# A change to a kernel

A Trainium2 kernel in raw Bass. Each change is traced through the code before it is run; then its result is given, and at the end why.

## The inputs

From the reference program:

~~~python
D_MODEL = 1024
BATCH = 1
SEQ = 128
DEPTH = 4
DEC_BATCH = 1
DEC_SEQ = 128
PAST_LEN = 128
GRID_W = 64
N_MIXERS = 3
N_A = (DEPTH + 2) // 3
N_B = (DEPTH + 1) // 3
N_C = DEPTH // 3
NORM_EPS = 1e-6
D_FF = 256 * ((8 * D_MODEL // 3 + 255) // 256)
FFN_CONV = 3
ML_D_IN = 2 * D_MODEL
ML_HEADS = 4
ML_DK = ML_D_IN // (2 * ML_HEADS)
ML_DV = ML_D_IN // ML_HEADS
ML_CONV = 3
ML_CHUNK = 128
HEAD_DIM = 64
SWA_HEADS = D_MODEL // HEAD_DIM
SWA_KV = SWA_HEADS // 4
SWA_WINDOW = 128
Q_BLOCK = 128
ROPE_BASE = 10000.0
NA_HEADS = D_MODEL // HEAD_DIM
NA_KH = 8
NA_KW = 16
NEG_INF = -1e30
kernel_name = 'hybrid_mlstm_swa_natten_diffusion_step'
~~~

The reference program's inputs, by name, type and shape:

~~~text
x_prompt: float32 [1, 128, 1024]
x_sample: float32 [1, 128, 1024]
state_mlstm_C: float32 [1, 2, 2, 4, 256, 512]
state_mlstm_n: float32 [1, 2, 2, 4, 256]
state_mlstm_m: float32 [1, 2, 2, 4]
cache_swa_k: float32 [1, 1, 4, 128, 64]
cache_swa_v: float32 [1, 1, 4, 128, 64]
cache_na_k: float32 [1, 1, 16, 128, 64]
cache_na_v: float32 [1, 1, 16, 128, 64]
c: float32 [1, 1024]
c_ctx: float32 [1024]
ada_w: float32 [4, 1024, 6144]
ada_b: float32 [4, 6144]
norm_w: float32 [4, 2, 1024]
final_norm_w: float32 [1024]
ffn_w_up: float32 [4, 1024, 5632]
ffn_conv_w: float32 [4, 3, 5632]
ffn_conv_b: float32 [4, 5632]
ffn_w_down: float32 [4, 2816, 1024]
ml_w_up: float32 [2, 1024, 4096]
ml_conv_w: float32 [2, 3, 2048]
ml_conv_b: float32 [2, 2048]
ml_w_qk: float32 [2, 2048, 2048]
ml_w_v: float32 [2, 2048, 2048]
ml_w_gate: float32 [2, 2048, 16]
ml_b_gate: float32 [2, 16]
ml_norm_w: float32 [2, 2048]
ml_skip: float32 [2, 2048]
ml_w_down: float32 [2, 2048, 1024]
swa_w_qkv: float32 [1, 1024, 1536]
swa_sink: float32 [1, 16]
swa_w_o: float32 [1, 1024, 1024]
na_w_qkv: float32 [1, 1024, 3072]
na_rpb: float32 [1, 16, 15, 31]
na_w_o: float32 [1, 1024, 1024]
~~~

## The kernel

This version passes the check below. Parts that the changes do not touch are left out, as marked.

~~~python
import math
import numpy as np
import concourse.bass as bass
import concourse.mybir as mybir
F32 = mybir.dt.float32
F32R = mybir.dt.float32r
ALU = mybir.AluOpType
ACT = mybir.ActivationFunctionType
AX_X = mybir.AxisListType.X
P = 128
D = 1024
DEPTH = 4
T = 128
NS = 2
TOK = NS * T
KD = D // P
DFF = 2816
FB = 2 * DFF // P
NJ = DFF // 256
DIN = 2 * D
KI = DIN // P
MH = 4
DK = DIN // (2 * MH)
DV = DIN // MH
HD = 64
NH = D // HD
# ... lines 27 to 29 left out
TILE = 2048
HALF = TILE // 2
RAW = 4
# ... lines 33 to 40 left out
MOD_SOURCE = [0, 1, 2, 5, 3, 4]
_SMALL = [("ident", 128), ("mask_f", 128), ("mask_b", 128), ("na_mask", 128), ("ones", 1), ("cos", 64),
          ("sin", 64), ("ffn_conv_w", DEPTH * 3 * FB), ("ffn_conv_b", DEPTH * FB), ("norm_w", DEPTH * 2 * KD),
          ("ml_conv_w", 2 * 3 * KI), ("ml_conv_b", 2 * KI), ("ml_norm_w", 2 * KI), ("ml_skip", 2 * KI),
          ("n0", 2 * 16), ("m0", 2), ("b_gate", 2), ("sink", NH), ("final_w", KD), ("cond", 2 * KD), ("ada_c", 2 * KD)]
# ... lines 46 to 51 left out
NORM_FILL = {0: (0, 0, 2), **{q: (1, 1, 3) for q in range(1, 2 * DEPTH - 1)}, 1: (0, 1, 4)}
CONV_FILL = {0: 3, 3: 2}
V_FILL = 1
HEAD_FILL = {0: [2, 3, 3, 2], 3: [0, 0, 0, 0]}
# ... lines 56 to 62 stand in the diff
    adas = iter([("ada", i, g) for i in range(DEPTH) for g in range(ADA_TILES)
                 if (i, g // ADA_PHASE) != (COLUMN_LAYER, 1)])
    def fill(count):
        order.extend(next(adas) for _ in range(count))
    def stage(tiles, q):
        order.append(tiles[0])
        fill(sum(NORM_FILL.get(q, NO_FILL)))
        order.extend(tiles[1:])
    fill(ADA_PHASE)
    for i in range(DEPTH):
        if MIXER[i] == "mlstm":
            stage([("ml_x", i, t) for t in range(8)], 2 * i)
            qk = [("ml_qk", i, g, k) for g in range(8) for k in range(2)]
            order.append(qk[0])
            fill(CONV_FILL[i])
            order += qk[1:]
            order += [("ml_v", i, 0, t) for t in range(8)]
            fill(V_FILL)
            order += [("ml_v", i, 1, t) for t in range(8)]
            z = [("ml_z", i, t) for t in range(8)]
            order += [z[0], ("ml_C", i, 0)]
            for h in range(MH):
                order.append(z[max(1, 2 * h)])
                fill(HEAD_FILL[i][h])
                if h:
                    order.append(z[2 * h + 1])
                if h + 1 < MH:
                    order.append(("ml_C", i, h + 1))
            order += [("ml_down", i, t) for t in range(8)]
        else:
            o = [("o", i, t) for t in range(4)]
            if MIXER[i] == "swa":
# ... lines 95 to 97 left out
                order.append(o[0])
                fill(7)
                order.append(o[1])
                fill(3)
            else:
# ... lines 103 to 105 left out
                order += halves[7:11]
                fill(1)
                order += [halves[11], o[0]]
                fill(7)
                order.append(o[1])
                fill(2)
            order += o[2:]
        up = [("ffn_up", i, j + half) for j in range(NJ) for half in (0, NJ)]
        stage(up[:4], 2 * i + 1)
        for j in range(2, NJ):
# ... lines 116 to 134 stand in the diff
    return w[k0 * P:(k0 + nk) * P, c0:c0 + nc].reshape(nk, P, nc).transpose(1, 0, 2).reshape(P, nk * nc)
def unit(u, nk):
    if nk == KD and u < 4 * nk:
        half, rest = divmod(u, 2 * nk)
        pair, rest = divmod(rest, nk)
        return pair, half * nk // 2 + rest // 2, rest % 2
    pair, rest = divmod(u, 2 * nk)
# ... lines 142 to 144 left out
def units(w, t):
    out = []
    for u in range(16 * t, 16 * t + 16):
        pair, k, rest = unit(u, w.shape[0] // P)
        o = 2 * pair + rest
        out.append(w[k * P:(k + 1) * P, o * P:(o + 1) * P])
    return np.concatenate(out, 1)
def host_tile(tile, w):
    kind, i = tile[0], tile[1]
    j = ML_INDEX.get(i, 0)
    if kind == "ada":
# ... lines 156 to 164 stand in the diff
        return chunked(w["ml_w_up"][j], 0, 8, DIN + 256 * tile[2], 256)
    if kind == "ml_qk":
        return chunked(w["ml_w_qk"][j], 8 * tile[3], 8, 256 * tile[2], 256)
    if kind == "ml_v":
        return chunked(w["ml_w_v"][j], 2 * tile[3], 2, 1024 * tile[2], 1024)
    if kind == "ml_C":
        c = w["state_mlstm_C"][0, j, :, tile[2]]
        return c.reshape(2, 2, P, DV).transpose(2, 0, 1, 3).reshape(P, TILE)
    if kind == "ml_down":
        return units(w["ml_w_down"][j], tile[2])
    if kind == "q":
        return chunked(w["swa_w_qkv"][0], 4 * tile[3], 4, 512 * tile[2], 512)
    if kind == "kv":
        return chunked(w["swa_w_qkv"][0], 4 * tile[2], 4, 1024, 512)
    if kind == "qkv":
        return chunked(w["na_w_qkv"][0], 4 * tile[4], 4, 1024 * tile[2] + 512 * tile[3], 512)
    if kind == "o":
        return units(w["swa_w_o" if MIXER[i] == "swa" else "na_w_o"][0], tile[2])
    if kind == "ffn_up":
# ... lines 184 to 186 left out
def columns(v):
    return np.asarray(v).reshape(-1, P).T
def host_arrays(w):
    f = np.float32
    stream = np.empty((NT, P, TILE), f)
    for n, tile in enumerate(ORDER):
        stream[n] = host_tile(tile, w)
    small = np.zeros((P, NSMALL), f)
    def put(name, a, rows=P):
        a = np.asarray(a, f)
        small[:rows, COL[name]:COL[name] + a.shape[1]] = a
    r = np.arange(P)
    put("ident", np.eye(P))
    put("mask_f", np.where(r[:, None] <= r[None, :], 0.0, NEG))
    put("mask_b", np.where(r[:, None] >= r[None, :], 0.0, NEG))
    col = r % 64
    start = np.clip(col - 8, 0, 64 - 16)
    ok = (col[None, :] >= start[:, None]) & (col[None, :] < start[:, None] + 16)
    put("na_mask", np.where(ok, 0.0, NEG))
    put("ones", np.ones((P, 1)))
    inv = np.power(f(10000.0), -np.arange(16, dtype=f) / f(16))
    ang = np.stack([(r // 64).astype(f)[:, None] * inv, col.astype(f)[:, None] * inv], 1)
    cos, sin = np.cos(ang), np.sin(ang)
    put("cos", np.stack([cos, cos], 2).reshape(P, 64))
    put("sin", np.stack([-sin, sin], 2).reshape(P, 64))
# ... lines 212 to 219 left out
    for j in range(2):
        small[0:MH, COL["m0"] + j] = w["state_mlstm_m"][0, j, 0]
        small[32:32 + MH, COL["m0"] + j] = w["state_mlstm_m"][0, j, 1]
        small[0:16, COL["b_gate"] + j] = w["ml_b_gate"][j]
    put("final_w", columns(w["final_norm_w"]))
    put("sink", np.broadcast_to(w["swa_sink"][0][HEAD_ORDER], (P, NH)))
    put("cond", np.stack([columns(w["c_ctx"]), columns(w["c"][0])], 2).reshape(P, 2 * KD))
    put("ada_c", np.concatenate([columns(w["ada_b"][COLUMN_LAYER].reshape(6, D)[v]) for v in MOD_SOURCE[2:4]], 1))
    ada_b = np.zeros((DEPTH, 4, 32, 3, ADA_N), f)
    ada_b[:, :, 0:NS] = w["ada_b"].reshape(DEPTH, 6, D)[:, MOD_SOURCE].reshape(DEPTH, 3, 4, 1, ADA_N).transpose(0, 2, 3, 1, 4)
    dq = np.arange(T)
    dr = (dq // 64)[None, :] - (dq // 64)[:, None] + 7
    dc = np.clip((dq % 64)[None, :] - (dq % 64)[:, None], -15, 15) + 15
# ... lines 233 to 238 stand in the diff
        "ada_b": ada_b.reshape(DEPTH, P, 3 * ADA_N),
        "w_gate": np.stack([chunked(w["ml_w_gate"][j], 0, KI, 0, 16) for j in range(2)]),
        "rpb": np.ascontiguousarray(rpb.transpose(1, 0, 2)).reshape(T, NH * T),
        "swa_cache": np.concatenate([np.repeat(w[n][0, 0].transpose(1, 0, 2), 2, axis=1).reshape(T, 2 * KV * HD)
                                     for n in ("cache_swa_k", "cache_swa_v")], 1),
        "na_cache": np.concatenate([w["cache_na_k"][0, 0].transpose(1, 0, 2).reshape(T, D),
                                    w["cache_na_v"][0, 0].transpose(1, 0, 2).reshape(T, D)], 1),
    }
OUTPUTS = [("y_prompt", (1, T, D)), ("y_sample", (1, T, D)), ("new_C", (1, 2, 2, MH, DK, DV)),
           ("new_n", (1, 2, 2, MH, DK)), ("new_m", (1, 2, 2, MH)),
           ("swa_k", (1, 1, KV, T, HD)), ("swa_v", (1, 1, KV, T, HD)),
           ("na_k", (1, 1, NH, T, HD)), ("na_v", (1, 1, NH, T, HD))]
def build(nc, io):
    base = (nc.sbuf_base + 63) // 64 * 64
    KB = 1024
    def sb(name, cols, dt, at, rows=P):
        return nc.alloc_sbuf_tensor_at(name, [rows, cols], dt, offset=base + at)
    raw = [sb(f"raw{r}", TILE, F32, 8 * KB * r) for r in range(RAW)]
    spl_hi = [sb(f"spl_hi{r}", HALF, F32R, 32 * KB + 4 * KB * r) for r in range(SPL)]
    spl_lo = [sb(f"spl_lo{r}", HALF, F32R, 48 * KB + 4 * KB * r) for r in range(SPL)]
    x = sb("x", KD * TOK, F32, 64 * KB)
    H = sb("H", 2 * KD * TOK, F32R, 72 * KB)
    rA, rB, rX, rT, rW = 88 * KB, 120 * KB, 152 * KB, 168 * KB, 184 * KB
# ... lines 262 to 264 left out
    B = sb("B", 2 * KI * TOK, F32R, rB)
# ... lines 266 to 268 left out
    v = sb("v", NS * DIN, F32, rB)
    ST = sb("ST", MH * TOK, F32, rB + 16 * KB)
    knat = sb("knat", D, F32, rB + 20 * KB)
    c_stage = sb("c_stage", TILE, F32, rB + 24 * KB)
    PT = ST
    stage_a = [rT + 8 * KB, rB + 24 * KB]
    E, Pw, Em, den = ([sb(f"{name}{b}", 2 * TOK, F32, stage_a[b] + 2 * KB * o) for b in range(2)]
                      for o, name in enumerate(("E", "Pw", "Em", "den")))
# ... lines 277 to 279 left out
    kw += [kw[0], sb("kw3", 2 * DK, F32, rB + 16 * KB)]
    hn = sb("hn", NS * DV, F32, rW + 4 * KB)
    xa = sb("xa", KD * TOK, F32, rT)
# ... lines 283 to 287 left out
    wg_lo = sb("wg_lo", KI * 16, F32R, rT + 2 * KB)
    Q = sb("Q", KD * TOK, F32, rT)
    K = sb("K", KD * TOK, F32, rT + 8 * KB)
    t1 = [sb(f"t1_{b}", 2 * TOK, F32, rW + 2 * KB * b) for b in range(2)]
# ... lines 292 to 297 stand in the diff
    wide = [sb(f"wide{b}", 2 * T, F32, rW + 4 * KB + KB * b) for b in range(2)]
    rows_out = nc.dram_tensor("rows_out", (2, 36, 2 * TOK + T), F32, kind="Internal").ap()
    tg, tv, sg, gt = ([sb(f"{name}{b}", 2 * TOK, F32, rX + 4 * KB * o + 2 * KB * b) for b in range(2)]
                      for o, name in enumerate(("tg", "tv", "sg", "gt")))
    up = [sb(f"up{b}", 2 * TOK, F32, rW + 2 * KB * b) for b in range(3)]
    G = sb("G", 4 * NJ * TOK, F32R, rA)
    qrow = sb("qrow", NS * D, F32, rA)
    krow = sb("krow", NS * D, F32, rA + 8 * KB)
    vrow = sb("vrow", NS * D, F32, rA + 16 * KB)
    rope_t = sb("rope_t", 512, F32, rA + 28 * KB)
    rope_u = sb("rope_u", 512, F32, rA + 30 * KB)
    qT = sb("qT", KD * TOK, F32, rB)
    kT = sb("kT", KD * 3 * T, F32, rB + 8 * KB)
    cache = sb("cache", 2 * D, F32, rB + 20 * KB)
    Ea = [sb("Ea0", 4 * T, F32, rA + 24 * KB), sb("Ea1", 4 * TOK, F32, rB + 28 * KB)]
    Sa = sb("Sa", 4 * TOK, F32, rX)
    PTa = [sb("PTa0", 4 * T, F32, rT + 8 * KB), sb("PTa1", 4 * TOK, F32, rX + 4 * KB)]
    O_hi = sb("O_hi", KD * TOK, F32R, rW)
    O_lo = sb("O_lo", KD * TOK, F32R, rA)
    bias = sb("bias", NH * T, F32, rX + 8 * KB)
    yrow = sb("yrow", NS * D, F32, rA + 8 * KB)
    at = 192 * KB
    def small_sb(name, cols, dt=F32, rows=P):
        nonlocal at
        t = sb(name, cols, dt, at, rows)
        at += (cols * 4 + 63) // 64 * 64
# ... lines 324 to 327 left out
    coef_a = small_sb("coef_a", KD * NS)
    coef_b = small_sb("coef_b", KD * NS)
    coef_g = [small_sb(f"coef_g{v}", KD * NS) for v in range(2)]
    cond = small_sb("cond", KD * NS)
    cond_wide = small_sb("cond_wide", KD * ADA_M)
# ... lines 333 to 338 left out
    dots = small_sb("dots", 2 * KD * NS)
# ... lines 340 to 345 left out
    last_e = small_sb("last_e", 2 * MH)
# ... lines 347 to 353 left out
    assert base + at <= nc.sbuf_usable_end, (base, at)
# ... lines 355 to 363 left out
    def v3(ap, b):
        return ap.rearrange("p (a b) -> p a b", b=b)
    def halves(u):
        return UPS[u % 3][:, :].rearrange("p (b e t) -> p b e t", e=2, t=TOK)
# ... lines 368 to 374 stand in the diff
        wg_landed wg_hi_done wg_done gates_mm g16_done rows_landed row_dve row_act c_mm
        qk_evac qk_sum st_mm st_evac v_evac_a v_evac_d
        rows_kept bc_even bc_odd arg_done e_done em_done qs_done p_done den_mm den_done qs2_done qs_hi_done qs_lo_done pt_done var_done
        root_done hn_done ht_mm hc_done kw_done cn_mm cn_evac n_mm n_evac c_landed n_landed m_done m_landed
        z_silu z_mul z_hi z_lo
        up_hi up_sum tg_done cg_half cg_done tv_done cv_half cv_done sg_done gt_done ghi_done glo_done
        cache_landed bias_landed row_a row_d row_k row_v roped tq_mm tq_a tq_d tk_mm tk_a tk_d kv_landed
        s_mm nm_done exp_done esink_in esink_done rsum_done pn_done pt_mm pt_a pt_d o_mm o_hi o_lo
# ... lines 383 to 388 stand in the diff
        if n >= len(MAIN):
            return
        r = POS[MAIN[n]]
        landed(act, r)
        for h in halves:
# ... lines 394 to 396 left out
            act.activation(spl_hi[m % SPL][:, :], raw[r % RAW][:, h * HALF:(h + 1) * HALF],
                           ACT.Copy).then_inc(S["hi_done"], 1)
    def split_lo(dve, n, halves=(0, 1)):
        if n >= len(MAIN):
            return
        r = POS[MAIN[n]]
        for h in halves:
            m = 2 * n + h
            dve.wait_ge(S["hi_done"], m + 1)
            dve.tensor_tensor(spl_lo[m % SPL][:, :], raw[r % RAW][:, h * HALF:(h + 1) * HALF],
# ... lines 407 to 419 left out
    def state_queries(h, d=None):
        t = Q[:, 2 * h * TOK:(2 * h + 2) * TOK].rearrange("p (c d t) -> p c d t", c=2, d=2)
        return t if d is None else t[:, :, d, :]
    def y_columns(s, g):
        return yrow[:, s * D + g * TOK:s * D + (g + 1) * TOK]
# ... lines 425 to 428 left out
            ins.then_inc(self.sem, 1)
            self.n += 1
        def wait(self):
            self.eng.wait_ge(self.sem, self.n)
# ... lines 433 to 449 stand in the diff
            sp.dma_start(io["y_prompt"][0, :, 512:D], yrow[:, 512:D]).then_inc(S["y_landed"], 16)
            sp.wait_ge(S["yrow_d"], 4)
            sp.dma_start(io["y_sample"][0, :, 512:D], yrow[:, D + 512:2 * D]).then_inc(S["y_landed"], 16)
        @block.tensor
        def _(pe):
            def weights_stationary(n, chunk, k0, bank, first, last, norm=None):
                for h in range(2):
                    m = 2 * n + h
                    pe.wait_ge(S["lo_done"], m + 1)
                    for k in range(4):
                        if norm is not None and k % 2 == 0:
                            pe.wait_ge(S["h_done"], 4 * norm + 2 * h + k // 2 + 1)
                        for b in range(2):
# ... lines 463 to 467 left out
                            en = last and h == 1 and b == 1 and k == 3
# ... lines 469 to 472 left out
            def queries_keys(n, k0, banks):
                for h in range(2):
                    m = 2 * n + h
                    pe.wait_ge(S["lo_done"], m + 1)
                    for k in range(4):
                        kk = k0 + 4 * h + k
                        blocks = [slice(k * 256 + b * P, k * 256 + b * P + P) for b in range(2)]
                        for b, c in enumerate(blocks):
                            pe.matmul(v3(banks[b][:, :], TOK), spl_hi[m % SPL][:, c], B_both[:, kk], start=kk == 0, stop=False,
                                      skip_group_check=True)
                        for b, c in enumerate(blocks):
# ... lines 484 to 486 left out
            def wide_up(n, banks, norm=None):
                for h in range(2):
                    m = 2 * n + h
                    pe.wait_ge(S["lo_done"], m + 1)
                    for k in range(4):
                        kk = 4 * h + k
                        if norm is not None and k % 2 == 0:
                            pe.wait_ge(S["h_done"], 4 * norm + 2 * h + k // 2 + 1)
                        blocks = [slice(k * 256 + b * P, k * 256 + b * P + P) for b in range(2)]
                        for b, c in enumerate(blocks):
                            pe.matmul(banks[:, b * 512:(b + 1) * 512], spl_hi[m % SPL][:, c], H[:, kk * 512:(kk + 1) * 512],
                                      start=kk == 0, stop=False, skip_group_check=True)
                        for b, c in enumerate(blocks):
                            mm = pe.matmul(banks[:, b * 512:b * 512 + TOK], spl_lo[m % SPL][:, c],
                                           H[:, kk * 512:kk * 512 + TOK], start=False, stop=kk == KD - 1,
                                           skip_group_check=True)
                    mm.then_inc(S["half_used"], 1)
            def rows_stationary(n, chunk, first, last, free=None):
                for h in range(2):
                    m = 2 * n + h
                    pe.wait_ge(S["lo_done"], m + 1)
                    for s in range(NS):
# ... lines 509 to 511 left out
                        for a, parts in ((a_hi, (spl_hi, spl_lo)), (a_lo, (spl_hi,))):
                            for w in parts:
                                for c in range(2):
                                    st = first and h == 0 and a is a_hi and w is spl_hi
                                    en = last and h == 1 and a is a_lo
# ... lines 517 to 519 left out
            def half_rows(tile, banks, h_base=None):
                t = tile[-1]
                for h in range(2):
                    m = 2 * INDEX[tile] + h
                    pe.wait_ge(S["lo_done"], m + 1)
                    if h_base is not None:
                        pe.wait_ge(S["h_done"], h_base + 2 * t + h + 1)
                    for k in range(2):
                        for s in range(NS):
                            a_hi, a_lo = both_of(H)(4 * t + 2 * h + k, s)
                            for a, w in ((a_hi, spl_hi), (a_hi, spl_lo), (a_lo, spl_hi)):
                                mm = pe.matmul(banks[s][:, :], a, w[m % SPL][:, k * 512:(k + 1) * 512],
                                               start=t == h == k == 0 and a is a_hi and w is spl_hi,
                                               stop=t == h == k == 1 and a is a_lo, skip_group_check=True)
                    mm.then_inc(S["half_used"], 1)
            def project_wide(n0, t, nk, r, rows, chunk, ready):
                for h in range(2):
# ... lines 537 to 539 left out
                    for c in range(0, 8, 2):
# ... lines 541 to 544 left out
                        if pair < 3:
                            for o, b in enumerate(blocks):
# ... lines 547 to 549 left out
                            for o, b in enumerate(blocks):
# ... lines 551 to 555 left out
                        for o, b in enumerate(blocks):
# ... lines 557 to 562 left out
            def project(n0, t, nk, chunk, ready=None, halves=(0, 1)):
                for h in halves:
                    m = 2 * (n0 + t) + h
                    pe.wait_ge(S["lo_done"], m + 1)
                    if ready is not None:
# ... lines 568 to 578 left out
            def ada(i, g):
                phase, k = divmod(g, ADA_PHASE)
                r = POS["ada", i, g]
                if k == 0 and i + phase:
                    pe.wait_ge(S["modT_done"], mod_index(i, phase))
                landed(pe, r)
                for j in range(4):
                    mm = pe.matmul(ADA_PS[32 * j:32 * j + ADA_M, 0:ADA_N], cond_wide[:, k * ADA_M:(k + 1) * ADA_M],
                                   raw[r % RAW][:, j * ADA_N:(j + 1) * ADA_N], start=k == 0, stop=k == ADA_PHASE - 1,
                                   skip_group_check=True)
                mm.then_inc(S["ada_used"], 1)
            adas = iter(ADAS)
            def fill(count):
                for _ in range(count):
                    _, i, g = next(adas)
                    ada(i, g)
# ... lines 595 to 599 left out
            def col(t, k, s=None):
                o = k * TOK + (0 if s is None else s * T)
                return t[:, o:o + (TOK if s is None else T)]
# ... lines 603 to 623 left out
            def norm(q):
# ... lines 625 to 629 left out
                if late:
                    state(1, MH - 1, range(2))
                if q:
                    fill(before)
                    square_sums(q)
                    if late:
                        state(1, MH - 1, range(2, 3))
                    fill(between)
                    roots(q)
                    if late:
                        state(1, MH - 1, range(3, 4))
                fill(after)
            def mlstm(i):
# ... lines 643 to 683 left out
                for half in range(2):
# ... lines 685 to 691 left out
                    for t in range(8):
                        h, step = divmod(8 * half + t, 4)
# ... lines 694 to 704 left out
                for h in range(MH):
                    values(i, j, h)
                    if i == 0 or h + 1 < MH:
# ... lines 708 to 713 left out
                    if h + 1 == MH:
# ... lines 715 to 738 left out
            def values(i, j, h):
# ... lines 740 to 746 left out
                for d in range(2):
                    m = 2 * n + d
                    pe.wait_ge(S["lo_done"], m + 1)
                    for c in range(2):
                        o = slice((2 * c + d) * T, (2 * c + d + 1) * T)
                        for a, w in ((qs_hi, spl_hi), (qs_hi, spl_lo), (qs_lo, spl_hi)):
                            mm = pe.matmul(ACC[1][:, :], a[:, o], w[m % SPL][:, c * DV:(c + 1) * DV], start=False,
                                           stop=d == 1 and c == 1 and a is qs_lo, skip_group_check=True)
                    mm.then_inc(S["half_used"], 1)
            def state(j, h, parts=range(4)):
# ... lines 757 to 760 left out
                for part in parts:
                    d, c = divmod(part, 2)
# ... lines 763 to 767 left out
            def normalisers():
                for half in range(2):
                    mm = pe.matmul(UP[1][32 * half:32 * half + 2 * MH, :], last_e[:, :],
                                   knat[:, half * 512:(half + 1) * 512], start=True, stop=True)
                mm.then_inc(S["n_mm"], 1)
            def head_rows(j, h):
                q = 4 * j + h
                pe.wait_ge(S["hn_done"], 2 * q + 2)
                pe.wait_ge(S["cn_evac"], 4 * q + (4 if q < 2 * MH - 1 else 0))
# ... lines 777 to 781 left out
            def attention(i):
# ... lines 783 to 789 left out
                def queries(hh, banks, rows, roped=None):
# ... lines 791 to 794 left out
                    for b in range(2):
                        for p in range(4):
                            pr, s = 4 * hh + 2 * b + p // 2, p % 2
                            mm = pe.transpose(banks[b][:, p * T:(p + 1) * T],
                                              qrow[:, s * D + pr * P:s * D + (pr + 1) * P], ident)
# ... lines 800 to 994 left out
            def ffn(i):
# ... lines 996 to 998 left out
                for j in range(NJ):
                    for u in range(2 * j, 2 * j + 2):
                        if u >= 3:
                            pe.wait_ge(S["up_sum"], 2 * NJ * i + u - 2)
                        elif u == 2 and i + 1 == DEPTH:
                            pe.wait_ge(S["cn_evac"], 8 * MH)
# ... lines 1005 to 1017 left out
            pe.wait_ge(S["cond_done"], 1)
# ... lines 1019 to 1044 left out
        def _(act):
            def copy(out, in_, sem, scale=1.0):
                act.activation(out, in_, ACT.Copy, scale=scale).then_inc(S[sem], 1)
            def square(q, pair):
# ... lines 1049 to 1055 left out
                for c in range(parts):
                    if q == 0:
                        act.wait_ge(S["x_loaded"], 16)
# ... lines 1059 to 1085 left out
            def mlstm(i):
                j = ML_INDEX[i]
                act.dma_start(wg_raw[:, :], io["w_gate"][j]).then_inc(S["wg_landed"], 16)
# ... lines 1089 to 1113 left out
                for g in range(4):
                    split_hi(act, n0 + 2 * g + 1)
                    if g == 0:
# ... lines 1117 to 1122 left out
                        for k, (t, r) in enumerate([(gI, 0), (gF, 0), (gI, 32), (gF, 32)]):
# ... lines 1124 to 1151 left out
                for d in range(2):
                    act.dma_start(io["new_m"][0, j, d:d + 1, :].rearrange("a h -> h a"),
                                  m_out[32 * d:32 * d + MH, :]).then_inc(S["m_landed"], 16)
# ... lines 1155 to 1199 left out
                for h in range(1, MH):
                    if i == 0 or h + 1 < MH:
                        state(j, h)
                    if h + 1 < MH:
# ... lines 1204 to 1206 left out
                    if h + 1 < MH:
# ... lines 1208 to 1213 left out
                    if h + 1 < MH:
# ... lines 1215 to 1248 left out
            def state(j, h, parts=range(4)):
                q = 4 * j + h
                if q:
                    act.wait_ge(S["c_landed"], 32 * q)
                for e in parts:
                    act.wait_ge(S["cn_mm"], 4 * q + e + 1)
                    copy(c_stage[:, e * DV:(e + 1) * DV], ACC[2 + e % 2][:, :], "cn_evac")
                    if e == 3:
                        act.wait_ge(S["cn_evac"], 4 * q + 4)
                        for d in range(2):
                            act.dma_start(io["new_C"][0, j, d, h].rearrange("(c p) v -> p c v", p=P),
                                          v3(c_stage[:, d * HALF:(d + 1) * HALF], DV)).then_inc(S["c_landed"], 16)
            def normalisers(j):
# ... lines 1262 to 1264 left out
                copy(n_out[0:32 + 2 * MH, :], UP[1][0:32 + 2 * MH, :], "n_evac")
                act.wait_ge(S["n_evac"], j + 1)
                for h in range(MH):
                    r, o = 32 * (h // 2) + 2 * h, DK * (h % 2)
                    act.dma_start(io["new_n"][0, j, :, h], n_out[r:r + 2, o:o + DK]).then_inc(S["n_landed"], 16)
            def attention(i):
# ... lines 1271 to 1273 left out
                act.dma_start(cache[:, 0:2 * nb * P], io[name + "_cache"]).then_inc(S["cache_landed"], 16)
# ... lines 1275 to 1287 left out
                def export(which, view):
                    act.dma_start(io[f"{name}_{which}"][0, 0].rearrange("h t d -> t h d"), view
# ... lines 1290 to 1348 left out
                else:
                    act.dma_start(bias[:, :], io["rpb"]).then_inc(S["bias_landed"], 16)
# ... lines 1351 to 1392 left out
                    for which, t in zip("kv", (krow, vrow)):
                        export(which, t[:, 0:D].rearrange("p (h d) -> p h d", d=HD))
# ... lines 1395 to 1404 left out
                project(INDEX["o", i, 0], 4, KD, 2 * i + 1, 1)
            def ffn(i):
                n0 = INDEX["ffn_up", i, 0]
# ... lines 1408 to 1420 left out
                def high(u):
                    split_hi(act, n0 + u + 2, (0,))
                    tile_used(act, n0 + u)
                    if 2 * NJ * i + u >= 3:
                        done = NJ * i + (u - 3) // 2 + 1
                        act.wait_ge(S[("cg_done", "cv_done")[(u - 3) % 2]], done)
                    copy(v3(up[u % 3][:, :], TOK), halves(u)[:, :, 0], "up_hi")
                    split_hi(act, n0 + u + 2, (1,))
# ... lines 1429 to 1435 stand in the diff
                    high(2 * j)
                    taps(tg[j % 2], 2 * j, 0, "tg_done")
                    if j:
                        gated_hi(j - 1)
# ... lines 1440 to 1446 left out
                project(INDEX["ffn_down", i, 0], 11, 2 * NJ, 2 * i + 2, 1)
            act.dma_start(small[:, :], io["small"]).then_inc(S["loads"], 16)
            act.dma_start(x[:, :], io["x"]).then_inc(S["x_loaded"], 16)
            act.dma_start(ada_b[:, :], io["ada_b"][0]).then_inc(S["adab_landed"], 16)
            act.wait_ge(S["loads"], 16)
            act.activation(cond[:, :], sc("cond", 0, 2 * KD), ACT.Silu).then_inc(S["cond_silu"], 1)
            act.wait_ge(S["cond_silu"], 1)
            act.wait_ge(S["misc_init"], MISC_INIT)
            copy(cond_wide[:, :], gz[:, 0:1].to_broadcast([P, KD * ADA_M]), "cond_zero")
            act.wait_ge(S["cond_zero"], 1)
            copy(v3(cond_wide[:, :], ADA_M)[:, :, 0:NS], v3(cond[:, :], NS), "cond_done")
            act.dma_start(cond_row[:, :], io["cond_rows"]).then_inc(S["condr_landed"], 16)
            act.wait_ge(S["condr_landed"], 16)
            act.activation(cond_row[:, :], cond_row[:, :], ACT.Silu).then_inc(S["condr_silu"], 1)
            act.wait_ge(S["condr_silu"], 1)
            act.dma_start(cond_out, cond_row[:, :]).then_inc(S["condr_kept"], 16)
            for k, name in enumerate(("z_silu",)):
# ... lines 1464 to 1467 left out
            for i in range(DEPTH):
# ... lines 1469 to 1474 left out
                if i + 1 < DEPTH:
                    act.wait_ge(S["modb_done"], mod_index(i, 2) + 1)
                    act.dma_start(ada_b[:, :], io["ada_b"][i + 1]).then_inc(S["adab_landed"], 16)
# ... lines 1478 to 1485 left out
            act.dma_start(io["y_sample"][0, :, 0:512], yrow[:, D:D + 512]).then_inc(S["y_landed"], 16)
            for name, count in (("y_landed", 4), ("c_landed", 16), ("n_landed", 8), ("m_landed", 4), ("kv_landed", 4)):
                act.wait_ge(S[name], 16 * count)
        @block.vector
        def _(dve):
            link = Link(dve, "dve_link")
            row = Link(dve, "row_dve")
            def copy_mod(i, phase):
                dve.wait_ge(S["ada_used"], INDEX["ada", i, ADA_PHASE * (phase + 1) - 1] + 1)
# ... lines 1495 to 1497 left out
            def mod_columns(i, phase):
# ... lines 1499 to 1501 left out
                for n, coef in enumerate(coef_g if phase == 1 else (coef_b, coef_a)):
# ... lines 1503 to 1505 left out
                if phase != 1:
                    dve.wait_ge(S["modT_done"], mod_index(i, phase) + 1)
                    nw = sc("norm_w", (2 * i + phase // 2) * KD, KD)
                    link(dve.scalar_tensor_tensor(v3(coef_a[:, :], 2), v3(coef_a[:, :], 2), 1.0,
                                                  nw.unsqueeze(2).to_broadcast([P, KD, 2]), ALU.add, ALU.mult))
            def scaled(pair, last):
# ... lines 1512 to 1516 left out
                if last:
# ... lines 1518 to 1520 left out
            def residual(r, pair):
                wide = WIDE.index(r) if r in WIDE else None
                if wide is not None and pair < 3:
                    for e in range(2):
                        for c in range(4):
                            k, s = divmod(4 * pair + c, NS)
# ... lines 1527 to 1535 left out
                bank = ACC[0] if wide is not None else ACC[pair]
# ... lines 1537 to 1544 left out
            def inverse_rms(q):
                link.wait()
                dve.wait_ge(S["ssq_mm"], q + 1)
                dve.tensor_scalar(var[:, :], MISC[:, 0:NS], 1.0, D * EPS, ALU.mult, ALU.add).then_inc(S["xvar_done"], 1)
# ... lines 1549 to 1552 left out
            def norm(q):
# ... lines 1554 to 1559 left out
                for g in range(4):
# ... lines 1561 to 1565 left out
                        ins = dve.tensor_tensor(v3(hf[g % 2][:, :], T), v3(xa[:, g * 512:(g + 1) * 512], T),
                                                coef_a[:, 4 * g:4 * g + 4].unsqueeze(2).to_broadcast([P, 4, T]), ALU.mult)
                    ins.then_inc(S["hm_done"], 1)
                    if q == 0 and g == 1:
                        split_lo(dve, 0)
# ... lines 1571 to 1585 stand in the diff
                for t in range(begin, count):
# ... lines 1587 to 1594 stand in the diff
                        scaled(pair, r == 2 * DEPTH - 1)
            def splits(n0, count):
                for t in range(count):
                    split_lo(dve, n0 + t + 1)
            def side_taps(dst, bank, blk, before, after, half_sem, half_base, done_sem):
                views = []
                for b in range(2):
                    o = slice(b * TOK, (b + 1) * TOK)
                    views.append((v3(dst[:, o], T), v3(bank[:, o], T)))
                for b, (d, p) in enumerate(views):
# ... lines 1605 to 1607 left out
                for b, (d, p) in enumerate(views):
# ... lines 1609 to 1614 left out
            def mlstm(i):
# ... lines 1616 to 1638 left out
                def with_low(dst, g, done, scale):
                    for b in range(2):
                        o = slice(g * 512 + b * TOK, g * 512 + (b + 1) * TOK)
                        dve.wait_ge(S["qk_evac"], 16 * j + 2 * done + b + 1)
# ... lines 1643 to 1645 left out
                for g in range(4):
                    split_lo(dve, n0 + 2 * g + 1)
                    if g == 2 and i:
                        dve.wait_ge(S["dot_done"], 32)
                        for n, coef in enumerate(coef_g):
                            link(dve.tensor_tensor(v3(coef[:, :], NS), v3(dots[:, n * KD * NS:(n + 1) * KD * NS], NS),
                                                   sc("ada_c", n * KD, KD).unsqueeze(2).to_broadcast([P, KD, NS]), ALU.add))
# ... lines 1653 to 1656 left out
                    if g == 2:
# ... lines 1658 to 1661 left out
                        def scan(dst, src, add, op, initial):
                            for r0, step in ((0, 1), (32, -1)):
                                for s in range(NS):
                                    o = slice(s * T, (s + 1) * T)
                                    rows = slice(r0, r0 + MH)
# ... lines 1667 to 1674 left out
                        scan(gG, gc, False, ALU.max,
                             lambda r0, s: sc("m0", j, rows=MH, r0=r0) if s else 0.0)
# ... lines 1677 to 1683 left out
                        for r0, last in ((0, TOK + T - 1), (32, TOK)):
                            dve.tensor_scalar(m_out[r0:r0 + MH, :], RB[r0:r0 + MH, last:last + 1], -1.0, None,
# ... lines 1686 to 1699 left out
                for half in range(2):
                    n0 = INDEX["ml_v", i, half, 0]
                    for t in range(8):
                        split_lo(dve, n0 + t + 1)
                        h, step = divmod(8 * half + t, 4)
                        if step == 0:
                            arguments(j, h)
                        elif step == 2:
                            reciprocals(j, h)
                        elif step == 3:
# ... lines 1710 to 1743 left out
                for h in range(1, MH):
                    head(i, j, h)
                    if h + 1 < MH:
                        queries(j, h + 1)
                    split_z(2 * h + 1)
                    if h + 1 == MH:
# ... lines 1750 to 1752 left out
                    if h + 1 < MH:
# ... lines 1754 to 1759 left out
                    if h + 1 < MH:
# ... lines 1761 to 1763 left out
            def arguments(j, h):
                q = 4 * j + h
                dve.wait_ge(S[("bc_even", "bc_odd")[h % 2]], 48 * (q // 2 + 1))
                for d, mask in enumerate(("mask_f", "mask_b")):
# ... lines 1768 to 1837 left out
            def attention(i):
# ... lines 1839 to 1843 left out
                def rows(t, hh, bank):
                    dve.tensor_copy(t[:, D + hh * 512:D + (hh + 1) * 512], bank[:, :]).then_inc(S["row_d"], 1)
# ... lines 1846 to 1897 left out
                if a == 0:
# ... lines 1899 to 1914 left out
                    rope(qrow, D, 1)
# ... lines 1916 to 1925 left out
                    rope(qrow, D + 512, 2)
# ... lines 1927 to 2015 left out
                project(INDEX["o", i, 0], 4, KD, 2 * i, 1, lambda: mod_columns(i, 2))
            def ffn(i):
                n0 = INDEX["ffn_up", i, 0]
# ... lines 2019 to 2030 left out
                for j in range(NJ):
# ... lines 2032 to 2037 left out
                    if i + 1 < DEPTH:
                        if j == 5:
                            copy_mod(i + 1, 0)
                        elif j == 7:
# ... lines 2042 to 2048 left out
                    if k >= 2:
                        dve.wait_ge(S["ghi_done"], k - 1)
                    dve.tensor_tensor(gt[j % 2][:, :], sg[j % 2][:, :], tv[j % 2][:, :], ALU.mult).then_inc(S["gt_done"], 1)
                gated_lo(NJ - 1)
                if i + 1 == DEPTH:
# ... lines 2054 to 2060 stand in the diff
            dve.wait_ge(S["loads"], 16)
            for name, n in (("norm_w", 2 * DEPTH * KD), ("final_w", KD)):
                link(dve.tensor_scalar(sc(name, 0, n), sc(name, 0, n), math.sqrt(D), None, ALU.mult))
            inverse_rms(0)
            for g in range(4):
# ... lines 2066 to 2078 left out
            dve.tensor_scalar(var[:, :], MISC[:, 0:NS], 1.0, D * EPS, ALU.mult, ALU.add).then_inc(S["xvar_done"], 1)
# ... lines 2080 to 2086 left out
        def _(pool):
            chain = Link(pool, "pool_chain")
            zeroed = [gI, gF, gA, gM, gb, gc, gG, gz]
            for t in zeroed:
                pool.memset(t[:, :], 0.0).then_inc(S["misc_init"], 1)
            pool.memset(half_pow[:, :], -0.5).then_inc(S["misc_init"], 1)
            assert len(zeroed) + 1 == MISC_INIT
            pool.memset(credit[0:1, 6:7], 0.0).then_inc(S["xcs_done"], 2)
            pool.wait_ge(S["misc_init"], MISC_INIT)
            pool.wait_ge(S["loads"], 16)
            def square_total(q):
                done = 3 * q
                for k in range(3):
                    pool.wait_ge(S["sq_done"], 5 * q + (2, 3, 3)[k])
                    if k:
                        pool.wait_ge(S["sqa_done"], done + k)
                    elif q:
# ... lines 2104 to 2116 left out
            for i in range(DEPTH):
                norm(2 * i)
                if MIXER[i] == "mlstm":
# ... lines 2120 to 2127 left out
                    for h in range(MH):
# ... lines 2129 to 2141 left out
                    for h in range(MH):
# ... lines 2143 to 2161 left out
def kernel(**inputs):
# ... lines 2163 to 2165 left out
    arrays = {f"in_{k}": np.ascontiguousarray(a) for k, a in
              host_arrays({k: np.asarray(a) for k, a in inputs.items()}).items()}
    io = {}
    for k, a in arrays.items():
        io[k[3:]] = nc.dram_tensor(k, a.shape, F32, kind="ExternalInput").ap()
    for name, shape in OUTPUTS:
        io[name] = nc.dram_tensor(f"out_{name}", shape, F32, kind="ExternalOutput").ap()
    build(nc, io)
    r = run_bass_kernel_spmd(nc, [arrays], core_ids=[0])
    return tuple(r.results[0][f"out_{name}"] for name, _ in OUTPUTS)
~~~

## The check

Each version is built for the chip and then run in the instruction-level simulator with its race detector on. The run must end, and the outputs must be finite and agree with the reference within bounds. A version can fail by a data race, a semaphore race, a deadlock, NaN or inf, wrong values, a read of memory that it has not written, or a refusal by the build. The simulator fills memory that was never written with NaN and refuses most reads of bytes that still belong to an earlier tile. The race detector takes semaphore waits and drains, with what follows from them, as order. Queue order serves between TensorE's matmuls and transposes, except in the row-tile case below; on another engine it does not order a compute instruction's write after an earlier compute instruction's read, whatever the distance. It also counts as data races, when nothing orders them, two engines on one PSUM bank and 32-partition quadrant, reads included; two matmuls from different row tiles of one tiling mode into one bank and quadrant; and two Pool instructions in which different Q7 cores both read or both write the same 16 partitions, the cores being counted from each operand's start partition. A wait on an engine's compute instruction covers its earlier compute instructions. Most reads of SBUF or PSUM bytes last written under another tensor's name are refused, padding included.

## Change 1, to the kernel above

~~~diff
--- before.py
+++ after.py
@@ -56,7 +56,8 @@
 FFN_FILL = {2: 1, 3: 1, 4: 1}
 NO_FILL = (0, 0, 0)
 COLUMN_LAYER = 3
-COLUMN_AT = [2, 4, 6, 8]
+COLUMN_AT = {0: (1, 3, 5, 6, 8), 1: (1, 3, 5, 6, 8), 2: (1, 3, 5, 6, 8, 9)}
+COLUMN_UNITS = [(i, t) for i, at in COLUMN_AT.items() for t in at]
 WIDE = [r for r in range(2 * DEPTH) if r % 2 or MIXER[r // 2] == "mlstm"]
 def stream_order():
     order = []
@@ -116,19 +117,15 @@
             order += up[2 * j:2 * j + 2]
             if i + 1 < DEPTH:
                 fill(FFN_FILL.get(j, 0))
-        for t in range(11):
-            order.append(("ffn_down", i, t))
-            if i in (1, 2) and t in COLUMN_AT:
-                order.append(("ada_column", COLUMN_LAYER, 4 * (i - 1) + COLUMN_AT.index(t)))
+        order += [("ffn_down", i, t) for t in range(11)]
     assert next(adas, None) is None
     return order
 ORDER = stream_order()
 NT = len(ORDER)
 POS = {tile: n for n, tile in enumerate(ORDER)}
 ADAS = [tile for tile in ORDER if tile[0] == "ada"]
-COLUMNS = [tile for tile in ORDER if tile[0] == "ada_column"]
-MAIN = [tile for tile in ORDER if tile[0] not in ("ada", "ada_column")]
-INDEX = {tile: n for tiles in (MAIN, ADAS, COLUMNS) for n, tile in enumerate(tiles)}
+MAIN = [tile for tile in ORDER if tile[0] != "ada"]
+INDEX = {tile: n for tiles in (MAIN, ADAS) for n, tile in enumerate(tiles)}
 def mod_index(i, phase):
     return 3 * i + phase - ((i, phase) > (COLUMN_LAYER, 1))
 def chunked(w, k0, nk, c0, nc):
@@ -156,9 +153,6 @@
         p, k = divmod(tile[2], ADA_PHASE)
         rows = w["ada_w"][i][k * P:(k + 1) * P]
         return np.concatenate([rows[:, v * D:(v + 1) * D] for v in MOD_SOURCE[2 * p:2 * p + 2]], 1)
-    if kind == "ada_column":
-        o = P * tile[2]
-        return np.concatenate([w["ada_w"][i][:, v * D + o:v * D + o + P].T for v in MOD_SOURCE[2:4]], 1)
     if kind == "ml_x":
         return chunked(w["ml_w_up"][j], 0, 8, 256 * tile[2], 256)
     if kind == "ml_z":
@@ -233,6 +227,8 @@
     rpb = w["na_rpb"][0][HEAD_ORDER][:, dr, dc]
     return {
         "stream": stream, "small": small,
+        "ada_cols": np.stack([np.ascontiguousarray(w["ada_w"][COLUMN_LAYER][:, v * D + g * P:v * D + (g + 1) * P].T)
+                              for g in range(KD) for v in MOD_SOURCE[2:4]]),
         "cond_rows": np.concatenate([w["c_ctx"].reshape(-1), w["c"][0].reshape(-1)]).reshape(16, P).astype(f),
         "x": np.concatenate([w["x_prompt"][0], w["x_sample"][0]], 0).T.reshape(KD, P, TOK).transpose(1, 0, 2)
              .reshape(P, KD * TOK),
@@ -292,6 +288,7 @@
     ow = [sb(f"ow{b}", 2 * TOK, F32, rW + 4 * KB + 2 * KB * b) for b in range(2)]
     cond_all = sb("cond_all", NS * D, F32, rB + 12 * KB)
     product = sb("product", D, F32, rB + 20 * KB)
+    column = [sb(f"column{b}", D, F32, rB + 24 * KB + 4 * KB * b) for b in range(2)]
     cond_out = nc.dram_tensor("cond_out", (16, P), F32, kind="Internal").ap()
     RB = sb("RB", 2 * TOK, F32, rW)
     RBW = sb("RBW", T, F32, rW + 2 * KB)
@@ -368,7 +365,7 @@
     def beside(t, g, e):
         return t[:, g * 1024:(g + 1) * 1024].rearrange("p (k e t) -> p k e t", e=2, t=TOK)[:, :, e]
     names = """raw0 raw1 raw2 raw3 hi_done lo_done half_used
-        loads x_loaded cond_silu cond_zero cond_done ada_used dot_done condr_landed condr_silu condr_kept conda_landed misc_init
+        loads x_loaded cond_silu cond_zero cond_done ada_used dot_done column0 column1 condr_landed condr_silu condr_kept conda_landed misc_init
         adab_landed modb_done modT_mm modT_done
         sq_done sqa_done ssq_mm xvar_done pool_chain rstd_done rbc_mm hm_done hf_done hhi_done h_done x_done x_half dve_link
         xm_hi xm_lo t1_done conv_half conv_done xc_done xc_hi xc_lo xcs_done
@@ -383,6 +380,7 @@
         xa_done yt_mm yrow_a yrow_d y_landed""".split()
     S = {n: nc.alloc_semaphore(n) for n in names}
     raw_landed = [S[f"raw{r}"] for r in range(RAW)]
+    column_landed = [S[f"column{b}"] for b in range(2)]
     def landed(eng, n):
         eng.wait_ge(raw_landed[n % RAW], 16 * (n // RAW + 1))
     def split_hi(act, n, halves=(0, 1)):
@@ -433,17 +431,25 @@
     with nc.Block() as block:
         @block.sync
         def _(sp):
+            def column_load(u):
+                if u >= 2:
+                    sp.wait_ge(S["dot_done"], 2 * u - 2)
+                sp.dma_start(column[u % 2][:, :], io["ada_cols"][u]).then_inc(column_landed[u % 2], 16)
             for n in range(RAW):
                 sp.dma_start(raw[n][:, :], io["stream"][n]).then_inc(raw_landed[n], 16)
             for n in range(RAW, NT):
                 last = ORDER[n - RAW]
                 if last[0] == "ada":
                     sp.wait_ge(S["ada_used"], INDEX[last] + 1)
-                elif last[0] == "ada_column":
-                    sp.wait_ge(S["dot_done"], 4 * INDEX[last] + 4)
                 else:
                     sp.wait_ge(S["lo_done"], 2 * INDEX[last] + 2)
                 sp.dma_start(raw[n % RAW][:, :], io["stream"][n]).then_inc(raw_landed[n % RAW], 16)
+                if last[0] == "ffn_up" and last[1] in COLUMN_AT and last[2] in (16, 18):
+                    column_load(COLUMN_UNITS.index((last[1], COLUMN_AT[last[1]][0])) + (last[2] - 16) // 2)
+                if last[0] == "ffn_down" and (last[1], last[2] - 1) in COLUMN_UNITS[:-2]:
+                    u = COLUMN_UNITS.index((last[1], last[2] - 1))
+                    if COLUMN_UNITS[u + 2][0] == last[1]:
+                        column_load(u + 2)
             sp.wait_ge(S["yrow_a"], 2)
             sp.dma_start(io["y_prompt"][0, :, 0:512], yrow[:, 0:512]).then_inc(S["y_landed"], 16)
             sp.wait_ge(S["yrow_d"], 2)
@@ -1429,7 +1435,7 @@
                 split_hi(act, n0 + 1)
                 for j in range(NJ):
                     k = NJ * i + j
-                    if j == 6 and i in (1, 2):
+                    if j == 6 and i in COLUMN_AT:
                         act.wait_ge(S["condr_kept"], 16)
                         act.dma_start(cond_all[:, :], cond_out.rearrange("a b -> (a b)").unsqueeze(0)
                                       .to_broadcast([P, NS * D])).then_inc(S["conda_landed"], 16)
@@ -1571,15 +1577,15 @@
                     if g:
                         h_lo(g - 1)
                 h_lo(3)
-            def dot(g, n):
-                r = POS["ada_column", COLUMN_LAYER, g]
-                landed(dve, r)
-                dve.wait_ge(S["conda_landed"], 16 * (g // 4 + 1))
+            def dot(i, u):
+                g, n = divmod(u, 2)
+                dve.wait_ge(column_landed[u % 2], 16 * (u // 2 + 1))
+                dve.wait_ge(S["conda_landed"], 16 * (i + 1))
                 for s in range(NS):
-                    o, done = (n * KD + g) * NS + s, 4 * g + 2 * n + s
+                    o, done = (n * KD + g) * NS + s, 2 * u + s
                     if done:
                         dve.wait_ge(S["dot_done"], done)
-                    dve.scalar_tensor_tensor(product[:, :], raw[r % RAW][:, n * D:(n + 1) * D], 1.0,
+                    dve.scalar_tensor_tensor(product[:, :], column[u % 2][:, :], 1.0,
                                              cond_all[:, s * D:(s + 1) * D], ALU.mult, ALU.mult,
                                              accum_out=dots[:, o:o + 1]).then_inc(S["dot_done"], 1)
             def project(n0, count, nk, r, begin=0, columns=None, dots_of=None):
@@ -1587,8 +1593,8 @@
                     split_lo(dve, n0 + t + 1)
                     if t == begin and columns is not None:
                         columns()
-                    if dots_of is not None and 2 <= t <= 9:
-                        dot(4 * dots_of + (t - 2) // 2, t % 2)
+                    if (dots_of, t) in COLUMN_UNITS:
+                        dot(dots_of, COLUMN_UNITS.index((dots_of, t)))
                     for pair in ends_pair(nk, t):
                         pair_used(dve, n0, nk, pair)
                         residual(r, pair)
@@ -2054,7 +2060,7 @@
                     link(dve.tensor_copy(v3(coef_a[:, :], NS), sc("final_w", 0, KD).unsqueeze(2)
                                          .to_broadcast([P, KD, NS])))
                 project(INDEX["ffn_down", i, 0], 11, 2 * NJ, 2 * i + 1, 1,
-                        dots_of=i - 1 if i in (1, 2) else None)
+                        dots_of=i)
             for k, name in enumerate(("conv_done", "xc_lo", "z_mul", "z_lo")):
                 dve.memset(credit[0:1, k:k + 1], 0.0).then_inc(S[name], 2)
             dve.wait_ge(S["misc_init"], MISC_INIT)
~~~

### Trace

1. Hunks in order.
   - `COLUMN_AT` becomes a dict over layers 0, 1, 2, with 5+5+6 = 16 `COLUMN_UNITS`.
   - `stream_order` drops `ada_column`; `MAIN` and `INDEX` follow.
   - `host_tile` loses that kind, and `host_arrays` gains `ada_cols`.
   - `column[0..1]`, 4 KiB each, go to `rB + 24 KB` and `rB + 28 KB`.
   - Semaphores `column0` and `column1` are added, with the list `column_landed`.
   - SP gets `column_load`, triggered at `ffn_up` 16 and 18 and in `ffn_down`.
   - ACT fills `cond_all` in layer 0 too.
   - DVE `dot(i, u)` reads `column`, and `project` dispatches by unit; the call passes `dots_of=i`.

2. Host data. `w["ada_w"][3][:, v*D+g*P : v*D+(g+1)*P].T` is [128, 1024], and the stack with g outer and v inner gives (16, 128, 1024). Unit u is g = u//2, n = u%2, matching `g, n = divmod(u, 2)`. The target `o = (n*KD+g)*NS+s` covers 32 columns of `dots`, n = 0 filling 0..15 and n = 1 filling 16..31. The consumer uses `dots[:, n*KD*NS:...]`. The values agree.

3. Ring of raw slots. Without `ada_column`, SP waits `ada_used` or `lo_done` for the tile four back. `POS`, `landed` and `INDEX` all derive from the new `ORDER`. The wait `dot_done >= 4*INDEX+4` left together with the dots' reads of `raw`, so no reader of a raw slot is left uncovered.

4. Column loads by hand. Layer 0: `ffn_up` 16 loads u=0 and 18 loads u=1. At `ffn_down` 2 (dot t=1, u=0), u=2 is loaded; at 4, u=3; at 6, u=4. Units 3 and 4 would lead to 5 and 6, which belong to layer 1, so they are skipped. Layer 1 starts with `COLUMN_UNITS.index((1,1))` = 5, then 6, then 7, 8, 9. Layer 2 starts with 10, 11, then u=10..13 bring 12..15; `[:-2]` excludes 14 and 15. Each unit is loaded once, in order.

5. Can the counts be met early or never? Load u waits `dot_done >= 2u-2`; the slot's former unit u-2 ends at 2(u-2)+2 = 2u-2. That is exact. Dot 5 waits `column1 >= 16*3`; loads 1, 3 and 5 make 48. Dot 15 waits 128 from eight loads. Two loads on one semaphore are never in flight together, since the second waits for dots that waited for the first. `conda_landed` is 16, 32, 48 for layers 0, 1, 2. The final `dot_done >= 32` in layer 3 is met.

6. Does SP lock up? At `ffn_down` 2 in layer 0, SP has already waited `lo_done` for that tile. DVE splits it at t=1 through `split_lo(dve, n0+t+1)`, then runs dot u=0 directly. Column 0 was sent during the up phase, and `cond_all` was sent by ACT at j=6. SP waits `dot_done >= 2` briefly, with other raw tiles already resident. At t=9 in layer 2, unit 15 was asked for at `ffn_down` 7 after dot 13 (t=6). No cycle appears.

7. DVE operands: two SBUF tensors at partition 0, fp32, with an fp32 accumulator output. Both inputs start in the same quadrant, which the Trainium skill (VectorE: DVE Perf Modes) gives as the safe form. `product` is rewritten after `dot_done >= done`, so consecutive dots are ordered.

8. Addresses. rB = 120 KB. `G` takes 4*11*256*4 = 45056 B from 88 KB, ending at 132 KB. `cond_all` is 132..140, `product` 140..144, `column0` 144..148 and `column1` 148..152. They overlap neither each other nor `G`. Other names on 144..152 are `B`, `c_stage` (`rB + 24 KB`, 8 KiB), stage 1 of `E`/`Pw`/`Em`/`den`, `cache` up to 148, and `Ea1` at 148..152.

9. Layers 1 and 2: do `cache` and `Ea1` have open readers when SP writes? They are used by compute before the attention output. SP's load follows `lo_done` of a late `ffn_up` tile, whose split follows reuse of split slots by PE, itself past attention. The following layer's `cache` DMA on ACT comes after the norm on the residual, which DVE issued after its dots. The exact lines 1271 to 1273 are left out, but the chain through `x_done` looks natural.

10. Layer 0 is new ground for these bytes. Who touched 144..152 last there? `state(0, 3)` on ACT copies four parts into `c_stage`, waits `cn_evac >= 16`, and issues two DMAs from `c_stage` to `new_C` with `.then_inc(S["c_landed"], 16)`. These bring `c_landed` to 128. They read all of 144..152 KB.

11. Which wait orders their end before `column_load(0)`? SP's waits up to there are `ada_used`, `lo_done`, and none on `c_landed`; `if u >= 2` skips even `dot_done` for units 0 and 1. ACT's printed waits on `c_landed` are `32*q`: 96 before head 3, then 128 only at q=4 in layer 3, plus the final 256. `lo_done` proves that DVE has split, and through ACT and PE that the DMAs were issued, but not that they finished reading. The Trainium skill (DMA: Bandwidth & Descriptors) makes the completion semaphore the ordering an author has; a different queue gives none.

12. Could a left-out line in layer 0's ml_down or FFN wait for `c_landed` 128? The former kernel's FFN in layer 0 wrote nothing at 144..152: `G` ends at 132, and `cond_all` and `product` were not used there. The first later write visible under a name that reaches these bytes was layer 1's `cache` DMA (`cache` spans 140..148), so a wait would naturally sit in the attention's left-out opening, after layer 0's column loads. The diff adds no wait. Elapsed time makes an actual clash unlikely, but the detector asks for order, not distance.

13. The new layer 0 `cond_all` (132..140) and `product` (140..144) lie over `v`, `ST`, `kw3` and `knat`, which printed code reads by compute engines. ACT at j=6 follows PE results of the FFN, so those close without DMA completion.

14. Weighing: arithmetic, counts and data are sound. The standing fault is the SP DMA write into `column0` in layer 0 against the ACT-queue DMA read of `c_stage` for head 3, with no wait on `c_landed` 128 between. The forecast is a data race, reduced only by the chance that an unprinted line before layer 0's `ffn_up` waits for it.

Verdict before the run: it fails with a data race (chance of passing: 22 in 100).

### Result

The version failed with a data race.

~~~text
RaceCondition: Single-core race (core 0)
WRITE(column0_101) without proper synchronization with prior op READ(c_stage_69) that updates c_landed to 112, but this WRITE only waited on c_landed >= 96. Both are SDMA packets (numbered per (queue, engine) ring, over the whole run, in the order their producers registered them): prior is packets on HWDGE queue of Activation (qActDynamicHW) engines 0,1,2,3,4,5,6,7,8,9,10,11,12,13,14,15 (#32 on engine 0); current is packets on HWDGE queue of SP (qSPDynamicHW) engines 0,1,2,3,4,5,6,7,8,9,10,11,12,13,14,15 (#108 on engine 0): different DMA queues, and nothing but a waited semaphore orders packet [cut]
Prior Instruction I-13033 : ACT DMACopy wait:S[cn_evac]>=16 out=[dt.float32@out_new_C_set+393216:[[512, 128], [65536, 2], [1, 512]]] in=[dt.float32@c_stage_69_set:[[2048, 128], [512, 2], [1, 512]]] queue=qActDynamicHW mode=Copy oob_is_err=True cce_op=AluOpType.bypass single_packet=False ant_dge_precooked=True  update:S[c_landed]+=16
Current Instruction I-387 :  SP DMACopy out=[dt.float32@column0_101_set:[[1024, 128], [1, 1024]]] in=[dt.float32@in_ada_cols_set:[[1024, 128], [1, 1024]]] queue=qSPDynamicHW mode=Copy oob_is_err=True cce_op=AluOpType.bypass single_packet=False ant_dge_precooked=True  update:S[column0]+=16
~~~

## Trying a fix

Step 11 found it: the 112 is head 3's first `c_stage` DMA, the 96 is what orders SP's `column0` write. `column1` lies over the bytes that the second reads, which ends at 128. One SP wait for `32 * MH` must cover units 0 and 1; the message is cut after "orders packet".

~~~diff
--- before.py
+++ after.py
@@ -435,4 +435,6 @@
                 if u >= 2:
                     sp.wait_ge(S["dot_done"], 2 * u - 2)
+                else:
+                    sp.wait_ge(S["c_landed"], 32 * MH)
                 sp.dma_start(column[u % 2][:, :], io["ada_cols"][u]).then_inc(column_landed[u % 2], 16)
             for n in range(RAW):
~~~

Layer 0 adds 4 times 32 to `c_landed`, so 128 means that both halves of `c_stage` have been read. ACT issues those DMAs before its FFN, so SP cannot block them, and layer 3's increments follow ACT's own wait for 128. Later units inherit the order on SP. The remaining risk is a second race that this one hid, over `cond_all` in layer 0 or over `Ea1` and `cache`, whose orderings rest partly on left-out lines. Chance of passing: 80 in 100.

The patched version passed the check.

The run confirms that a wait for `32 * MH` on SP removes the reported race and that the check finds no other; the patched version was not run on a chip. The patch cures the fault and keeps the whole change. The wait at unit 1 adds nothing, as SP has already passed it at unit 0. SP gives up the freedom to send unit 0, and the raw tiles queued behind it, before head 3's state has left `c_stage`.

## Why change 1 failed

The rule, from the message and the DMA page of the Trainium skill, is that only a waited completion semaphore orders DMAs on different queues. Before the change no printed line of layer 0's FFN wrote these bytes; what guarded the next writer is left out. A chip has the same hazard: a late reader could put weights into `new_C`. The load is issued only after `lo_done` of an `ffn_up` tile midway through the FFN, so a clash is unlikely in time (an inference, not run).

The trace in hindsight. The forecast of the trace was right, by the reported cause. Steps 10 and 11 decided it, and they hold. Steps 9, 12 and 13 rested partly on left-out lines: step 9 on "looks natural", and step 12 on where a wait "would naturally sit". Step 13 is false in one point: it says that printed code reads `v`, `ST` and `kw3`, but of its four names only `knat` is read in a printed line. The message settles step 12's doubt, since the first load has no wait on the last state DMAs before it. The patched version leaves the waits of the loads in layers 1 and 2 and the layer 0 `cond_all` and `product` accesses unchanged, and the check found no race there.

To carry over. When a DMA destination is laid over a reused region or its use moves to an earlier layer, list every earlier DMA that reads those bytes. Require that a wait or an explicit drain that proves each of them complete (for a read, the full count of a later DMA of its queue on the same engines does so too), on the engine that issues the write or on one that it follows, comes before the write, unless the write follows the read within one ring. The issue of a read, or compute progress that waits on no completion, does not show that the read has ended.
